# A change to a kernel

A Trainium2 kernel in raw Bass. Each change is traced through the code before it is run; then its result is given, and at the end why.

## The inputs

From the reference program:

~~~python
D_MODEL = 1024
BATCH = 1
SEQ = 256
DEPTH = 1
N_MOD = 6
EPS = 1e-6
GM_CHUNK = 128
GM_HEAD = 128
GM_GROUPS = D_MODEL // GM_HEAD
GM_WIDTH = GM_GROUPS * GM_HEAD
SSM_INNER = 2 * D_MODEL
SSM_HEAD_DIM = 64
SSM_HEADS = SSM_INNER // SSM_HEAD_DIM
SSM_GROUPS = 8
SSM_STATE = 128
SSM_CONV = 4
SSM_CHUNK = 128
CONV_DIM = SSM_INNER + 2 * SSM_GROUPS * SSM_STATE
D_FF = 4 * D_MODEL
IN_SIZES = (GM_WIDTH, GM_WIDTH, SSM_INNER, CONV_DIM, SSM_HEADS, D_MODEL, D_MODEL)
IN_WIDTH = sum(IN_SIZES)
DEPTH_2 = 2
N_MIXERS = 3
D_FF_2 = 2816
LN_EPS = 1e-5
DEEPNORM_ALPHA = (2 * DEPTH_2) ** 0.25
DEEPNORM_BETA = (8 * DEPTH_2) ** -0.25
A_HEADS = 8
A_HEAD_DIM = D_MODEL // A_HEADS
MOBA_BLOCK = 256
MOBA_TOPK = 3
MOBA_Q_CHUNK = 32
REL_BUCKETS = 32
REL_MAX_EXACT = REL_BUCKETS // 2
REL_MAX_DIST = 128
POOL_WINDOWS = (2, 4, 8, 16)
POOL_GROUP = D_MODEL // len(POOL_WINDOWS)
C_HEADS = 4
C_HEAD_DIM = D_MODEL // C_HEADS
C_CONV = 4
C_CHUNK = 64
_drawn_inputs = setup_inputs
def setup_inputs(seed=0):
    out = dict(first_inputs(seed))
    for name, value in second_inputs(seed + 1).items():
        if name != "x":
            out[name + "_2"] = value
    return out
def setup_inputs(seed=0):
    import zlib
    import numpy as np
    out = dict(_drawn_inputs(seed))
    spreads = {}
    factors = {'b_mod': 3.4,
     'gm_norm_w': 22.004,
     'gm_bs': 4.761,
     'conv_b': 8.0,
     'd_skip': 6.682,
     'ssm_norm_w': 6.571,
     'rel_bias_2': 4.799}
    for name, (base, spread) in spreads.items():
        noise = np.random.default_rng([zlib.crc32(name.encode()), seed]).standard_normal(out[name].shape)
        drawn = base * np.exp(spread * noise) if base else spread * noise
        out[name] = jnp.asarray(drawn.astype(out[name].dtype))
    for name, factor in factors.items():
        out[name] = (out[name] * factor).astype(out[name].dtype)
    return out
~~~

## The kernel

This version passes the check below. Parts that the changes do not touch are left out, as marked.

~~~python
import concourse.bass as bass
from concourse import mybir
from contextlib import ExitStack
F32 = mybir.dt.float32
F32R = mybir.dt.float32r
ACT = mybir.ActivationFunctionType
ALU = mybir.AluOpType
AX = mybir.AxisListType
P = 128
T = 256
TT = T // P
D = 1024
KD = D // P
CHUNK = 512
PANEL = 4 * CHUNK
BANKS = 4
RAW = 4
SPLIT = 2
EPS = 1e-6
LN_EPS = 1e-5
ALPHA = (2 * 2) ** 0.25
HEADS = 8
HEAD_DIM = 128
SCALE = HEAD_DIM ** -0.5
SSM_HEADS = 32
HP = 64
SSM_GROUPS = 8
CONV = 4
WINDOWS = (2, 4, 8, 16)
MASKED = -1e30
BIAS_COLS = 2 * T
STAGES = (
# ... lines 33 to 41 left out
INDEX = {s[0]: n for n, s in enumerate(STAGES)}
NORMED = ("out", "ff2", "down0", "att_out", "down1", "down2", "pool_out", "down3")
_ALL = ("mod", "act", "gate", "conv", "mix", "add1", "relu2", "glu", "deep", "keep", "scale")
COUNTED = {
# ... lines 46 to 51 left out
def panels_of(stage):
    name, kb, groups, kind = stage
    return kb * groups // 4
def before(sem, stage):
    return sum(s[2] for s in STAGES[:stage] if s[3] in COUNTED[sem])
FIRST_PANEL = [sum(map(panels_of, STAGES[:n])) for n in range(len(STAGES) + 1)]
FIRST_GROUP = [sum(s[2] for s in STAGES[:n]) for n in range(len(STAGES) + 1)]
PANELS = FIRST_PANEL[-1]
# ... lines 60 to 64 left out
NCOLS = _at
def two_blocks(nc, panels, x_in, c_in, cols_in, heads_in, ws_in, bs_in, wdt_in, rel_in, onehot_in, inv_in,
               skew, out):
    ctx = ExitStack()
    with ctx:
        def sb(name, shape, dt=F32, stack=ctx):
            return stack.enter_context(nc.sbuf_tensor(name, shape, dt))
# ... lines 72 to 75 left out
        XS = sb("XS", [P, KD, 2, T])
# ... lines 77 to 86 left out
        H = sb("H", [P, KD, 2, T], F32R, phase)
# ... lines 88 to 95 left out
        YA = sb("YA", [P, KD, 2, T], F32R, early)
# ... lines 97 to 103 left out
        MX = sb("MX", [P, KD, 2, T], F32R, after_ssd)
# ... lines 105 to 128 left out
        YB = sb("YB", [P, 16, 2, T], F32R, yb_stack)
# ... lines 130 to 134 left out
        HH = sb("HH", [P, 32, 2, T], F32R, mlp)
# ... lines 136 to 145 left out
        PG = sb("PG", [P, KD, 2, T], F32R, pooling)
# ... lines 147 to 155 left out
        banks = ctx.enter_context(nc.psum_tensor("banks", [P, 2 * BANKS, CHUNK], F32))
        def sem(name):
            return ctx.enter_context(nc.semaphore(name))
        loaded = [sem(f"panel_loaded_{r}") for r in range(RAW)]
        panel_hi, panel_lo, panel_used = sem("panel_hi"), sem("panel_lo"), sem("panel_used")
        corrected, summed, activated = sem("corrected"), sem("summed"), sem("activated")
# ... lines 162 to 165 left out
        S = {n: sem(n) for n in (
# ... lines 167 to 169 left out
            "wdt_hi wdt_lo dt_raw dt_corr dt_y dt_exp dt_one dt_ln dt_ea dt_a cum_done cum_got cum_hi cum_lo "
            "cb_done cb_copied cb_masked xt_done xdt_done row_done seg_done exp_done m_done y_done y_skip "
            "y_gated y_sq y_sums y_var y_root y_f y_hi y_lo "
            "rel_loaded rel_masked rev_done rev_copied rev_stored near_loaded "
# ... lines 174 to 181 left out
        def decay(n):
            flat = ev[:, :, :, :].rearrange("p a b t -> p (a b t)")
            return flat[:, n % 2 * 6 * P:(n % 2 + 1) * 6 * P]
        mod_tail = ev[0:2, :, :, :].rearrange("p a b t -> p (a b t)")[:, 12 * P:16 * P]
        def xdt(g, t):
            return XS[:, 4 + 2 * (g % 2) + t, 1, :]
        def stat_bank(stage):
            return 0 if stage is None else BANKS * (FIRST_GROUP[INDEX[stage] + 1] % 2)
        def by_group(t):
            return t.rearrange("p (g b) t -> p g b t", b=BANKS)
        def need(eng, s, value):
            if not (isinstance(value, int) and value <= 0):
                eng.wait_ge(s, value)
        def groups(eng, s, body):
            n = STAGES[s][2]
            if n >= 4 and s:
                with eng.Fori(0, n // 2) as turn:
                    body(2 * turn, 0, turn)
                    body(2 * turn + 1, 1, turn)
                if n % 2:
                    body(n - 1, 0, None)
            else:
                for g in range(n):
                    body(g, g % 2, None)
        def by_bank(s, g):
            return STAGES[s][0] in NORMED and isinstance(g, int) and g == STAGES[s][2] - 1
        def bank_count(s, b):
            return (BANKS - 1) * NORMED.index(STAGES[s][0]) + b + 1
        def split_slot(s, u, p):
            return (FIRST_PANEL[s] + 2 * u + p) % SPLIT
        def ahead(s, g, u, turn, p):
            q = FIRST_PANEL[s] + 2 * g + p + SPLIT
            place = FIRST_PANEL[s] + 2 * u + p + SPLIT
            if turn is None:
                return q, q % RAW, q % SPLIT, q // RAW
            return q, place % RAW, place % SPLIT, turn + place // RAW
        def through(s, g):
            kb = STAGES[s][1]
            return FIRST_PANEL[s] + (2 * g + 2 if kb == 8 else -(-kb * (g + 1) // 4))
        def run(eng, s, split, take_up):
            kb, n = STAGES[s][1:3]
            if kb == 8:
                def body(g, u, turn):
                    split(*ahead(s, g, u, turn, 0))
                    last = isinstance(g, int) and g == n - 1
                    if last:
                        take_up(s, g, (FIRST_GROUP[s] + u) % 2)
                    split(*ahead(s, g, u, turn, 1))
                    if not last:
                        take_up(s, g, (FIRST_GROUP[s] + u) % 2)
                groups(eng, s, body)
                return
            for q in range(FIRST_PANEL[s], FIRST_PANEL[s + 1]):
                a = q + SPLIT
                last = q == FIRST_PANEL[s + 1] - 1
                if a < PANELS and not last:
                    split(a, a % RAW, a % SPLIT, a // RAW)
                for g in range(n):
                    if through(s, g) == q + 1:
                        take_up(s, g, (FIRST_GROUP[s] + g) % 2)
                if a < PANELS and last:
                    split(a, a % RAW, a % SPLIT, a // RAW)
        @block.sync
# ... lines 245 to 252 left out
            def refill(n, r):
                sp.wait_ge(panel_lo, 2 * (RAW * n + r - RAW + 1))
                sp.dma_start(raw[:, r, :], panels[RAW * n + r]).then_inc(loaded[r], 16)
# ... lines 256 to 266 left out
        def _(pool):
# ... lines 268 to 291 left out
            pool.wait_ge(S["rev_stored"], 16)
            pairs = 2 * SSM_GROUPS
            for n in range(pairs + 5):
                if n < pairs and n % 2 == 0:
                    g = n // 2
                    pool.wait_ge(S["cb_copied"], g + 1)
                    both = cb[:, g % 2, :].rearrange("p (a i) -> p a i", i=P)[:, 0:3:2, :]
                    pool.affine_select(out=both, in_=both, compare_op=ALU.is_ge, fill=0.0, base=0,
                                       pattern=[[0, 2], [1, P]], channel_multiplier=-1).then_inc(S["cb_masked"], 1)
                if n < pairs:
                    pool.wait_ge(S["exp_done"], n + 1)
                    pool.wait_ge(S["cb_masked"], n // 2 + 1)
                    two = decay(n).rearrange("p (r i) -> p r i", r=2)
                    pool.tensor_tensor(two, two, cb[:, n // 2 % 2, :].unsqueeze(1).to_broadcast([P, 2, 3 * P]),
                                       ALU.mult).then_inc(S["m_done"], 1)
                if 2 <= n < pairs + 2:
                    m = n - 2
                    pool.wait_ge(S["y_skip"], m + 1)
                    pool.tensor_tensor(xbc[:, m, :], xbc[:, m, :], z_t[:, m, :], ALU.mult).then_inc(S["y_gated"], 1)
                if n >= 6 and n % 2 == 0:
                    g = (n - 6) // 2
                    two = slice(2 * g, 2 * g + 2)
                    pool.wait_ge(S["y_hi"], g + 1)
                    pool.tensor_tensor(YB[:, two, 1, :], xbc[:, two, :], YB[:, two, 0, :], ALU.subtract)\
                        .then_inc(S["y_lo"], 1)
            pool.wait_ge(panel_used, FIRST_PANEL[INDEX["out"]])
            row = HEADS * BIAS_COLS - 1
            skewed = skew.rearrange("q n -> (q n)")[P - 1:P - 1 + P * row].rearrange("(q n) -> q n", n=row)
            for h in range(HEADS):
                pool.dma_start(near[:, h, :], skewed[:, h * BIAS_COLS:h * BIAS_COLS + T]).then_inc(S["near_loaded"], 16)
            pool.wait_ge(panel_used, FIRST_PANEL[INDEX["ff1"]])
            pool.dma_start(inv[:, :, :], inv_in).then_inc(S["inv_loaded"], 16)
            for i in range(5):
# ... lines 325 to 330 left out
        def _(pe):
            def products(group_u, panel_slot, operand, k, starts, stops, chunks=range(4), ready=None, each=None):
# ... lines 333 to 335 left out
                for b, c in order:
                    acc = banks[:, BANKS * group_u + b, :]
                    at = c * CHUNK + b * P
                    kk = k + c - chunks[0]
                    if ready is not None and b == 0:
                        ready(kk + 1)
                    pair = operand[:, kk, :, :].rearrange("p a t -> p (a t)")
                    pe.matmul(acc, w_hi[:, panel_slot, at:at + P], pair,
                              start=starts and c == chunks[0], stop=False)
                    last = pe.matmul(acc[:, 0:T], w_lo[:, panel_slot, at:at + P], pair[:, 0:T],
                                     start=False, stop=stops and c == chunks[-1])
                    if each is not None and b < BANKS - 1 and c == chunks[-1]:
                        last.then_inc(each, 1)
                return last
            def psum_free(s, g):
                need(pe, summed, FIRST_GROUP[s] + g - 1)
            def stage_k8(name, operand, ready=None):
                s = INDEX[name]
                def body(g, u, turn):
                    for p in range(2):
                        pe.wait_ge(panel_lo, 2 * (FIRST_PANEL[s] + 2 * g + p + 1))
                        if p == 0:
                            psum_free(s, g)
                        first = isinstance(g, int) and g == 0
                        products((FIRST_GROUP[s] + u) % 2, split_slot(s, u, p), operand, 4 * p, p == 0, p == 1,
                                 ready=ready if first else None, each=bank_done if p and by_bank(s, g) else None)\
                            .then_inc(panel_used, 1)
                n = STAGES[s][2]
                if ready is None or n < 4:
                    groups(pe, s, body)
                    return
                body(0, 0, None)
                with pe.Fori(0, (n - 1) // 2) as turn:
                    body(2 * turn + 1, 1, turn)
                    body(2 * turn + 2, 0, turn)
                if n % 2 == 0:
                    body(n - 1, 1, None)
            def norm_block(n):
                return lambda k: pe.wait_ge(S["norm_lo"], KD * n + k)
            def operand_of(name, blocks):
                return lambda k: pe.wait_ge(operand_lo, before("operand", INDEX[name]) + -(-k // blocks))
            def stage_long(name, operand, kb, ready):
                s = INDEX[name]
                for q in range(panels_of(STAGES[s])):
                    pe.wait_ge(panel_lo, 2 * (FIRST_PANEL[s] + q + 1))
                    parts = {}
                    for c in range(4):
                        parts.setdefault((4 * q + c) // kb, []).append(c)
                    for g, chunks in parts.items():
                        k = 4 * q + chunks[0] - g * kb
                        if k == 0:
                            psum_free(s, g)
                        if g == 0:
                            ready(k + len(chunks))
                        last = products((FIRST_GROUP[s] + g) % 2, (FIRST_PANEL[s] + q) % SPLIT, operand, k,
                                        k == 0, k + len(chunks) == kb, chunks=chunks,
                                        each=bank_done if k + len(chunks) == kb and by_bank(s, g) else None)
                    last.then_inc(panel_used, 1)
            def mod_panel(s, g, p, acc):
                q = FIRST_PANEL[s] + 2 * g + p
                pe.wait_ge(panel_lo, 2 * (q + 1))
                if p == 0:
                    psum_free(s, g)
                for c in range(4):
                    w = slice(c * CHUNK, c * CHUNK + CHUNK)
                    pe.matmul(acc, c_r[:, 4 * p + c, :], w_hi[:, q % SPLIT, w], start=p == 0 and c == 0, stop=False)
                    last = pe.matmul(acc, c_r[:, 4 * p + c, :], w_lo[:, q % SPLIT, w], start=False,
                                     stop=p == 1 and c == 3)
                last.then_inc(panel_used, 1)
            def mod_columns(rows, to, n):
                for m in range(n):
                    last = pe.matmul(to[:, m:m + 1], rows[0:2, m * P:m * P + P], ones[0:2, 0:1], start=True, stop=True)
                last.then_inc(S["mod_cols"], 1)
            def stats(n, mean, stage=None):
                for m in range(KD):
                    pe.wait_ge(S["squares"], KD * n + m + 1)
                    rhs = XS[:, m, :, :].rearrange("p a t -> p (a t)") if mean else sq[:, m, :]
                    b = stat_bank(stage)
                    to = banks[:, b, :] if mean else banks[:, b, T:2 * T]
                    last = pe.matmul(to, mean_w[:, :], rhs, start=m == 0, stop=m == KD - 1)
                last.then_inc(S["stat_sums"], 1)
            def bias_rows():
                pe.wait_ge(S["rel_loaded"], 32)
                pe.wait_ge(S["rel_masked"], 1)
                for h in range(HEADS):
                    if h >= 2:
                        pe.wait_ge(S["rev_copied"], h - 1)
                    pe.matmul(banks[:, 1 + h % 2, :], rel[0:33, h:h + 1].to_broadcast([33, P]), onehot[:, :],
                              start=True, stop=True).then_inc(S["rev_done"], 1)
            pe.wait_ge(S["consts_ready"], 7)
            stats(0, False)
            bias_rows()
            pe.wait_ge(S["rev_copied"], HEADS)
            pe.wait_ge(S["c_lo"], 1)
            for g in range(4):
                for p in range(2):
                    mod_panel(0, g, p, banks[:, BANKS * (g % 2), :])
            pe.wait_ge(summed, 4)
            mod_columns(mod_row, banks[:, 7, 0:16], 16)
            stage_k8("u", H, norm_block(0))
            for name in ("v", "gate_a", "gate_b"):
                stage_k8(name, H)
            pe.wait_ge(summed, FIRST_GROUP[INDEX["branch_gm"]])
            stats(1, False)
            for m in range(KD):
# ... lines 441 to 452 left out
                    to = banks[:, (5, 6, 7, 0)[m // 2], (m % 2 * TT + t) * P:(m % 2 * TT + t + 1) * P]
                    pe.matmul(to, v_nat[:, m, t, :], ws[:, m, :], start=True, stop=False)
                    last = pe.matmul(to, ones[0:1, :], bs[0:1, m * P:m * P + P], start=False, stop=True)
                if m % 2:
                    last.then_inc(S["sgu_mix"], 1)
            stage_k8("branch_gm", YA, lambda k: pe.wait_ge(S["sgu_lo"], 4))
            stage_k8("xbc", H)
            stage_k8("z", H)
            pe.wait_ge(summed, FIRST_GROUP[INDEX["mod_rest"]])
            pe.wait_ge(S["wdt_lo"], 1)
            for t in range(TT):
                acc = banks[:, 4, t * 64:t * 64 + 64]
                for k in range(KD):
                    pe.matmul(acc, H[:, k, 0, t * P:t * P + P], wdt_r[:, k, :, :].rearrange("p a h -> p (a h)"),
                              start=k == 0, stop=False)
                    last = pe.matmul(acc[:, 0:32], H[:, k, 1, t * P:t * P + P], wdt_r[:, k, 0, :],
                                     start=False, stop=k == KD - 1)
            last.then_inc(S["dt_raw"], 1)
            a_v = dtv[:, 3, :, :]
            pe.wait_ge(S["dt_a"], 1)
            pe.matmul(banks[:, 5, 0:32], tri[:, :], a_v[:, 0, :], start=True, stop=True)
            pe.matmul(banks[:, 5, 32:64], ones[:, :], a_v[:, 0, :], start=True, stop=False)
            pe.matmul(banks[:, 5, 32:64], tri[:, :], a_v[:, 1, :], start=False, stop=True)
            pe.matmul(banks[0:32, 6, 0:P], a_v[:, 0, :], tri[:, :], start=True, stop=True)
            pe.matmul(banks[0:32, 6, P:T], a_v[:, 0, :], ones[:, :], start=True, stop=False)
            pe.matmul(banks[0:32, 6, P:T], a_v[:, 1, :], tri[:, :], start=False, stop=True)\
                .then_inc(S["cum_done"], 1)
            B = xbc[:, 16:24, :]
            C = xbc[:, 24:32, :]
            rest = INDEX["mod_rest"]
            def rest_columns(g):
                pe.wait_ge(summed, FIRST_GROUP[rest] + g + 1)
                mod_columns(mod_tail, banks[:, 1, 3 * P + 4 * g:3 * P + 4 * g + 4], 4)
            def scores_and_tokens(g):
                if g:
                    pe.wait_ge(S["cb_copied"], g)
                    rest_columns(g - 1)
                pe.matmul(banks[:, 1, 0:T], B[:, g, 0:P], C[:, g, :], start=True, stop=True)
                pe.matmul(banks[:, 1, T:3 * P], B[:, g, P:T], C[:, g, P:T], start=True, stop=True)\
                    .then_inc(S["cb_done"], 1)
                if g:
                    pe.wait_ge(S["xdt_done"], 2 * g)
                for t in range(TT):
                    for m in range(2):
                        last = pe.transpose(banks[:, 2, (2 * t + m) * P:(2 * t + m + 1) * P],
                                            xbc[:, 2 * g + m, t * P:t * P + P], ident[:, :])
                last.then_inc(S["xt_done"], 1)
            def decay_rows(n):
                if n >= 2:
                    pe.wait_ge(S["seg_done"], 4 * (n - 1))
                for r in range(2):
                    h = 2 * n + r
                    pick = ident_r[:, h:h + 1].to_broadcast([32, P])
                    pe.matmul(banks[:, 3 + n % 2, r * T:r * T + T], pick, cum_r[:, 0, :], start=True, stop=False)
                    last = pe.matmul(banks[:, 3 + n % 2, r * T:r * T + T], pick, cum_r[:, 1, :], start=False, stop=True)
                last.then_inc(S["row_done"], 1)
            def head_outputs(n):
                g = n // 2
                pe.wait_ge(S["m_done"], n + 1)
                pe.wait_ge(S["xdt_done"], 2 * (g + 1))
                if n >= 2:
                    pe.wait_ge(S["y_skip"], n - 1)
                m_of = decay(n)
                for r in range(2):
                    to = banks[HP * r:HP * r + HP, 5 + n % 2, 0:T]
                    cut = slice((n % 2 * 2 + r) * HP, (n % 2 * 2 + r + 1) * HP)
                    pe.matmul(to, xdt(g, 0)[:, cut], m_of[:, r * 3 * P:r * 3 * P + T], start=True, stop=False)
                    last = pe.matmul(to[:, P:T], xdt(g, 1)[:, cut], m_of[:, r * 3 * P + T:(r + 1) * 3 * P],
                                     start=False, stop=True)
                last.then_inc(S["y_done"], 1)
            def group_sums(g):
                pe.wait_ge(S["y_sq"], 2 * (g + 1))
                if g:
                    pe.wait_ge(S["y_var"], g)
                for m in range(2):
                    last = pe.matmul(banks[:, 7, 0:T], gmean_w[:, :], sq[:, 2 * (g % 2) + m, :],
                                     start=m == 0, stop=m == 1)
                last.then_inc(S["y_sums"], 1)
            pe.wait_ge(S["cum_lo"], 1)
            pe.wait_ge(S["cum_got"], 1)
            pe.wait_ge(S["ident_r_ready"], 1)
            pairs = 2 * SSM_GROUPS
            for n in range(pairs + 3):
                if n < pairs and n % 2 == 0:
                    scores_and_tokens(n // 2)
                if n < pairs:
                    decay_rows(n)
                    mod_panel(rest, n // 2, n % 2, banks[:, 0, :])
                if 0 < n <= pairs:
                    head_outputs(n - 1)
                if n >= 4 and n % 2 == 0:
                    group_sums((n - 4) // 2)
            pe.wait_ge(S["cb_copied"], SSM_GROUPS)
            rest_columns(SSM_GROUPS - 1)
            pe.wait_ge(S["mod_ready"], 2)
            stage_long("branch_ssm", YB, 16, lambda k: pe.wait_ge(S["y_lo"], k // 2))
            stage_k8("out", MX, operand_of("branch_ssm", 4))
            stats(2, False, "out")
            stage_k8("ff1", H, norm_block(1))
            stage_long("ff2", HH, 32, operand_of("ff1", 4))
            stats(3, False, "ff2")
            norm = [4]
            def feed_forward(i):
                stage_k8(f"gu{i}", H, norm_block(norm[0] - 2))
                stage_long(f"down{i}", HH, 22, operand_of(f"gu{i}", 2))
                stats(norm[0], True, f"down{i}")
                norm[0] += 1
            feed_forward(0)
            stage_k8("qkv", H, norm_block(norm[0] - 2))
            pe.wait_ge(summed, FIRST_GROUP[INDEX["att_out"]])
            for h in range(HEADS):
                for t in range(TT):
                    last = pe.transpose(banks[:, h // 2, (h % 2 * TT + t) * P:(h % 2 * TT + t + 1) * P],
                                        qkv[:, 16 + h, t * P:t * P + P], ident[:, :])
                if h % 2:
                    last.then_inc(S["vt_done"], 1)
            def att_scores(h):
                if h >= 2:
                    pe.wait_ge(S["s_max"], h - 1)
                to = banks[:, 4 + h % 2, :]
                pe.matmul(to[:, 0:P], qkv[:, h, 0:P], qkv[:, 8 + h, 0:P], start=True, stop=True)
                pe.matmul(to[:, P:3 * P], qkv[:, h, P:T], qkv[:, 8 + h, :], start=True, stop=True)\
                    .then_inc(S["s_done"], 1)
            def att_transpose(h):
                pe.wait_ge(S["p_norm"], h + 1)
                if h >= 1:
                    pe.wait_ge(S["pt_copied"], h)
                for n in range(3):
                    last = pe.transpose(banks[:, 6, n * P:n * P + P], probs[:, h % 2, n * P:n * P + P], ident[:, :])
                last.then_inc(S["pt_done"], 1)
            def att_values(h):
                pe.wait_ge(S["pt_copied"], h + 1)
                if h >= 1:
                    pe.wait_ge(S["o_copied"], h)
                pe.matmul(banks[:, 7, 0:T], v_tok[:, 0, h * P:h * P + P], probs_t[:, h % 2, 0:T], start=True, stop=False)
                pe.matmul(banks[:, 7, P:T], v_tok[:, 1, h * P:h * P + P], probs_t[:, h % 2, T:3 * P],
                          start=False, stop=True).then_inc(S["o_done"], 1)
# ... lines 590 to 604 left out
            s = INDEX["pool_group"]
            pe.wait_ge(panel_lo, 2 * (FIRST_PANEL[s] + 1))
            pe.wait_ge(summed, FIRST_GROUP[s])
            for m in range(KD):
                if m % 4 == 0:
                    pe.wait_ge(S["pool_lo"], m // 4 + 1)
                for k in range(2):
                    at = (m // 2) * CHUNK + k * T + (m % 2) * P
                    pair = PG[:, m // 2 * 2 + k, :, :].rearrange("p a t -> p (a t)")
                    acc = banks[:, BANKS * ((FIRST_GROUP[s] + m // 4) % 2) + m % 4, :]
                    pe.matmul(acc, w_hi[:, FIRST_PANEL[s] % SPLIT, at:at + P], pair, start=k == 0, stop=False)
                    last = pe.matmul(acc[:, 0:T], w_lo[:, FIRST_PANEL[s] % SPLIT, at:at + P], pair[:, 0:T],
                                     start=False, stop=k == 1)
            last.then_inc(panel_used, 1)
            stage_k8("pool_out", H, operand_of("pool_group", 4))
            stats(norm[0], True, "pool_out")
# ... lines 621 to 623 left out
        def _(act):
            def split(q, r, sl, turn):
                act.wait_ge(loaded[r], 16 * turn + 16)
                need(act, panel_used, q - SPLIT + 1)
                for half in range(2):
                    w = slice(half * PANEL // 2, (half + 1) * PANEL // 2)
                    act.activation(w_hi[:, sl, w], raw[:, r, w], ACT.Copy).then_inc(panel_hi, 1)
            def square(s, g, b):
                if b < BANKS - 1:
                    act.wait_ge(bank_x, bank_count(s, b))
                else:
                    act.wait_ge(posted, before("posted", s) + g + 1)
                act.activation(sq[:, BANKS * g + b, :], xb[:, BANKS * g + b, :], ACT.Square).then_inc(S["squares"], 1)
            def correction(s, g, G):
                kind = STAGES[s][3]
                if kind in ("act", "conv"):
                    need(act, activated, before("activated", s) + g - 1)
                elif kind in ("gate", "add1", "deep"):
                    need(act, posted, before("posted", s) + g - 1)
                elif kind in COUNTED["operand"]:
                    need(act, operand_lo, before("operand", s) + g - 1)
                elif kind == "keep":
                    need(act, summed, FIRST_GROUP[s] + g - 1)
                if by_bank(s, g):
                    for b in range(BANKS):
                        if b < BANKS - 1:
                            act.wait_ge(bank_done, bank_count(s, b))
                        else:
                            act.wait_ge(panel_used, through(s, g))
                        act.activation(ev[:, G, b, :], banks[:, BANKS * G + b, T:CHUNK], ACT.Copy)\
                            .then_inc(bank_corr if b < BANKS - 1 else corrected, 1)
                        if b:
                            square(s, g, b - 1)
                    square(s, g, BANKS - 1)
                    return
                act.wait_ge(panel_used, through(s, g))
                act.activation(ev[:, G, :, :], banks[:, BANKS * G:BANKS * G + BANKS, T:CHUNK], ACT.Copy)\
                    .then_inc(corrected, 1)
            def stage(name, post):
                def take_up(s, g, G):
                    if STAGES[s][3] != "mod":
                        correction(s, g, G)
                        post(s, g, G)
                run(act, INDEX[name], split, take_up)
            def nothing(s, g, G):
                pass
            def activate_into(func, dest):
                def post(s, g, G):
                    act.wait_ge(summed, FIRST_GROUP[s] + g + 1)
                    act.activation(by_group(dest[:, :, :])[:, g, :, :], ev[:, G, :, :], func).then_inc(activated, 1)
                return post
            def v_post(s, g, G):
                activate_into(ACT.Gelu_apprx_tanh, v_t)(s, g, G)
                act.wait_ge(activated, before("activated", s) + g + 1)
                act.activation(by_group(sq)[:, g, :, :], by_group(v_t[:, :, :])[:, g, :, :], ACT.Square)\
                    .then_inc(S["squares"], BANKS)
            def conv_first_tap(s, g, G):
                act.wait_ge(summed, FIRST_GROUP[s] + g + 1)
                for b in range(BANKS):
                    last = act.activation(ev[:, G, b, :], pad[:, b, 0:T], ACT.Identity, bias=conv_b[:, g, b:b + 1],
                                          scale=conv_w[:, g, CONV * b:CONV * b + 1])
                last.then_inc(S["conv_first"], 1)
            def conv_silu(s, g, G):
                act.wait_ge(posted, before("posted", s) + g + 1)
                act.activation(by_group(xbc[:, :, :])[:, g, :, :], ev[:, G, :, :], ACT.Silu).then_inc(activated, 1)
            def round_into(dest, blocks=BANKS):
                view = dest[:, :, 0, :].rearrange("p (g b) t -> p g b t", b=blocks)
                def post(s, g, G):
                    act.wait_ge(posted, before("posted", s) + g + 1)
                    act.activation(view[:, g, :, :], ev[:, G, 0:blocks, :], ACT.Copy).then_inc(operand_hi, 1)
                return post
            def glu_post(s, g, G):
                act.wait_ge(summed, FIRST_GROUP[s] + g + 1)
                act.activation(ev[:, G, 0:2, :], ev[:, G, 0:2, :], ACT.Silu).then_inc(activated, 1)
                round_into(HH, 2)(s, g, G)
            def squares_post(s, g, G):
                if by_bank(s, g):
                    return
                act.wait_ge(posted, before("posted", s) + g + 1)
                act.activation(by_group(sq)[:, g, :, :], by_group(xb)[:, g, :, :], ACT.Square)\
                    .then_inc(S["squares"], BANKS)
            act.wait_ge(S["tiny_set"], 1)
            def load_table(func):
                act.activation(tiny[:, 1:2], tiny[:, 0:1], func).then_inc(act_step, 1)
            def root(n):
                load_table(ACT.Sqrt)
                act.wait_ge(S["stat_var"], n + 1)
                act.activation(st[:, 1, :], st[:, 1, :], ACT.Sqrt).then_inc(S["stat_root"], 1)
            def norm_rounded(k, src, bias):
                for m in range(KD):
                    act.wait_ge(S["norm_y"], KD * k + m + 1)
                    if bias is None:
                        ins = act.activation(H[:, m, 0, :], src[:, m, :], ACT.Copy)
                    else:
                        ins = act.activation(H[:, m, 0, :], src[:, m, :], ACT.Identity, bias=bias[:, m:m + 1])
                    ins.then_inc(S["norm_hi"], 1)
# ... lines 720 to 755 left out
            G = FIRST_GROUP[s] % 2
            def conv_body(g, u, turn, silu=True):
                split(*ahead(s, g, u, turn, 0))
                split(*ahead(s, g, u, turn, 1))
                correction(s, g, (G + u) % 2)
                conv_first_tap(s, g, (G + u) % 2)
                if silu:
                    conv_silu(s, g - 1, (G + u + 1) % 2)
# ... lines 764 to 784 left out
            for n in range(pairs + 5):
                if n < pairs and n % 2 == 0:
                    g = n // 2
                    act.wait_ge(S["cb_done"], g + 1)
                    if g >= 2:
                        act.wait_ge(S["m_done"], 2 * (g - 1))
                    act.activation(cb[:, g % 2, :], banks[:, 1, 0:3 * P], ACT.Copy).then_inc(S["cb_copied"], 1)
                if n < pairs:
                    act.wait_ge(S["seg_done"], 4 * (n + 1))
# ... lines 794 to 820 left out
            def layer_norm(last=False):
                root(norms[0] + 1)
                if not last:
                    at = COLS["ln_b"] + KD * (norms[0] - 3)
                    norm_rounded(norms[0], xb, cols[:, at:at + KD])
                norms[0] += 1
            def feed_forward(i, last=False):
                load_table(ACT.Silu)
                stage(f"gu{i}", glu_post)
                stage(f"down{i}", squares_post)
                layer_norm(last)
# ... lines 832 to 869 left out
        def _(vec):
            steps = [0]
            def step(ins):
                steps[0] += 1
                ins.then_inc(vec_step, 1)
                vec.wait_ge(vec_step, steps[0])
            def mark(ins):
                steps[0] += 1
                ins.then_inc(vec_step, 1)
            def split(q, r, sl, turn):
                for half in range(2):
                    w = slice(half * PANEL // 2, (half + 1) * PANEL // 2)
                    vec.wait_ge(panel_hi, 2 * q + half + 1)
                    vec.tensor_tensor(w_lo[:, sl, w], raw[:, r, w], w_hi[:, sl, w], ALU.subtract).then_inc(panel_lo, 1)
            def take_sum(s, g, G, dest=None):
                vec.wait_ge(corrected, before("corrected", s) + g + 1)
                to = ev[:, G, :, :] if dest is None else dest
                vec.tensor_tensor(to, banks[:, BANKS * G:BANKS * G + BANKS, 0:T], ev[:, G, :, :], ALU.add)\
                    .then_inc(summed, 1)
            def own_sum(s, g):
                vec.wait_ge(summed, FIRST_GROUP[s] + g + 1)
            def bank_post(s, g, G, b, new_x):
                last = b == BANKS - 1
                e = ev[:, G, b, :]
                if last:
                    vec.wait_ge(corrected, before("corrected", s) + g + 1)
                else:
                    vec.wait_ge(bank_corr, bank_count(s, b))
                vec.tensor_tensor(e, banks[:, BANKS * G + b, 0:T], e, ALU.add).then_inc(summed if last else bank_sum, 1)
                if last:
                    own_sum(s, g)
                else:
                    vec.wait_ge(bank_sum, bank_count(s, b))
                new_x(BANKS * g + b, e).then_inc(posted if last else bank_x, 1)
            def stage(name, post, dest=None):
                def take_up(s, g, G):
                    if STAGES[s][3] == "mod":
                        vec.wait_ge(panel_used, through(s, g))
                        vec.tensor_copy(dest[0:2, g, :], banks[0:2, BANKS * G, :]).then_inc(summed, 1)
                        return
                    take_sum(s, g, G, None if dest is None else by_group(dest[:, :, :])[:, g, :, :])
                    post(s, g, G)
                run(vec, INDEX[name], split, take_up)
            def nothing(s, g, G):
                pass
            def lo_into(dest, blocks=BANKS):
                view = dest.rearrange("p (g b) a t -> p g b a t", b=blocks)
                def post(s, g, G):
                    vec.wait_ge(operand_hi, before("operand", s) + g + 1)
                    vec.tensor_tensor(view[:, g, :, 1, :], ev[:, G, 0:blocks, :], view[:, g, :, 0, :], ALU.subtract)\
                        .then_inc(operand_lo, 1)
                return post
            def glu_post(s, g, G):
                vec.wait_ge(activated, before("activated", s) + g + 1)
                vec.scalar_tensor_tensor(ev[:, G, 0:2, :], ev[:, G, 0:2, :], 0.5, ev[:, G, 2:4, :], ALU.mult, ALU.mult)\
                    .then_inc(posted, 1)
                lo_into(HH[:, 0:22, :, :], 2)(s, g, G)
            def relu2_post(s, g, G):
                own_sum(s, g)
                vec.scalar_tensor_tensor(ev[:, G, :, :], ev[:, G, :, :], 0.0, ev[:, G, :, :], ALU.max, ALU.mult)\
                    .then_inc(posted, 1)
                lo_into(HH[:, :, :, :])(s, g, G)
            def deep_x(m, e):
                return vec.scalar_tensor_tensor(xb[:, m, :], xb[:, m, :], ALPHA, e, ALU.mult, ALU.add)
            def gated_x(col):
                def new_x(m, e):
                    return vec.scalar_tensor_tensor(xb[:, m, :], e, mod[:, col + m:col + m + 1], xb[:, m, :],
                                                    ALU.mult, ALU.add)
                return new_x
            def stage_x(name, new_x, biased=0):
                def take_up(s, g, G):
                    if biased:
                        vec.wait_ge(S["norm_x"], KD * biased)
                    if by_bank(s, g):
                        for b in range(BANKS):
                            bank_post(s, g, G, b, new_x)
                        return
                    take_sum(s, g, G)
                    own_sum(s, g)
                    for b in range(BANKS):
                        last = new_x(BANKS * g + b, ev[:, G, b, :])
                    last.then_inc(posted, 1)
                run(vec, INDEX[name], split, take_up)
            def gate_post(s, g, G):
                own_sum(s, g)
                a = by_group(gate_a[:, :, :])[:, g, :, :]
                vec.tensor_tensor(a, a, ev[:, G, :, :], ALU.mult).then_inc(posted, 1)
            def mix_post(s, g, G):
                own_sum(s, g)
                e = ev[:, G, :, :]
                step(vec.tensor_tensor(e, e, by_group(gate_b[:, :, :])[:, g, :, :], ALU.mult))
                vec.tensor_tensor(e, e, by_group(gate_a[:, :, :])[:, g, :, :], ALU.add).then_inc(posted, 1)
                lo_into(MX[:, :, :, :])(s, g, G)
            def scale_post(s, g, G):
                own_sum(s, g)
                for b in range(BANKS):
                    at = COLS["pool_scale"] + BANKS * g + b
                    last = vec.tensor_scalar(ev[:, G, b, :], ev[:, G, b, :], cols[:, at:at + 1], None, ALU.mult)
                last.then_inc(posted, 1)
                lo_into(H[:, :, :, :])(s, g, G)
            def variance(n, mean, eps, stage=None):
                vec.wait_ge(S["stat_sums"], n + 1)
                b = stat_bank(stage)
                if mean:
                    step(vec.tensor_copy(st[:, 0, :], banks[:, b, 0:T]))
                    step(vec.tensor_tensor(st[:, 3, :], st[:, 0, :], st[:, 0, :], ALU.mult))
                    step(vec.tensor_tensor(st[:, 1, :], banks[:, b, T:2 * T], st[:, 3, :], ALU.subtract))
                    vec.tensor_scalar(st[:, 1, :], st[:, 1, :], 0.0, eps, ALU.max, ALU.add).then_inc(S["stat_var"], 1)
                else:
                    vec.tensor_scalar(st[:, 1, :], banks[:, b, T:2 * T], eps, None, ALU.add).then_inc(S["stat_var"], 1)
            def inverse_root(n, mean=False):
                vec.wait_ge(S["stat_root"], n + 1)
                step(vec.reciprocal(st[:, 2, :], st[:, 1, :]))
                if mean:
                    step(vec.scalar_tensor_tensor(st[:, 3, :], st[:, 0, :], -1.0, st[:, 2, :], ALU.mult, ALU.mult))
            def over_blocks(row):
                return row.unsqueeze(1).to_broadcast([P, BANKS, T])
            def apply_norm(k, dest, scale, bias, mean, operand=True):
                def scaled(m):
                    vec.scalar_tensor_tensor(dest[:, m, :], xb[:, m, :], scale[:, m:m + 1], st[:, 2, :], ALU.mult,
                                             ALU.mult).then_inc(S["norm_scaled" if mean else "norm_y"], 1)
                def centred(m):
                    vec.wait_ge(S["norm_scaled"], KD * (k - 3) + m + 1)
                    vec.scalar_tensor_tensor(dest[:, m, :], st[:, 3, :], scale[:, m:m + 1], dest[:, m, :], ALU.mult,
                                             ALU.add).then_inc(S["norm_y"], 1)
                def lo(m):
                    vec.wait_ge(S["norm_hi"], KD * k + m + 1)
                    if bias is None:
                        ins = vec.tensor_tensor(H[:, m, 1, :], dest[:, m, :], H[:, m, 0, :], ALU.subtract)
                    else:
                        ins = vec.scalar_tensor_tensor(H[:, m, 1, :], dest[:, m, :], bias[:, m:m + 1], H[:, m, 0, :],
                                                       ALU.add, ALU.subtract)
                    ins.then_inc(S["norm_lo"], 1)
                def biased(m):
                    vec.wait_ge(S["norm_y"], KD * k + m + 1)
                    vec.tensor_scalar(dest[:, m, :], dest[:, m, :], bias[:, m:m + 1], None, ALU.add)\
                        .then_inc(S["norm_x"], 1)
                for m in range(KD + 2):
                    if m < KD:
                        scaled(m)
                    if mean and 1 <= m <= KD:
                        centred(m - 1)
                    if m >= 2:
                        (lo if operand else biased)(m - 2)
            def mod_taken(n, taken, first, count, scales):
                vec.wait_ge(S["mod_cols"], 1 if n == 1 else 1 + SSM_GROUPS)
                step(vec.tensor_tensor(mod[:, first:first + count], taken,
                                       cols[:, COLS["b_mod"] + first:COLS["b_mod"] + first + count], ALU.add))
                vec.tensor_scalar(mod[:, scales:scales + 8], mod[:, scales:scales + 8], 1.0, None, ALU.add)\
                    .then_inc(S["mod_ready"], 1)
                vec.wait_ge(S["mod_ready"], n)
# ... lines 1021 to 1058 left out
            def conv_post(s, g, G):
                own_sum(s, g)
                vec.wait_ge(S["conv_first"], g + 1)
                for tap in range(1, CONV):
                    if tap > 1:
                        vec.wait_ge(S["conv_tap"], (CONV - 2) * g + tap - 1)
                    for b in range(BANKS):
                        w = conv_w[:, g, CONV * b + tap:CONV * b + tap + 1]
                        last = vec.scalar_tensor_tensor(ev[:, G, b, :], pad[:, b, tap:tap + T], w, ev[:, G, b, :],
                                                        ALU.mult, ALU.add)
                    last.then_inc(S["conv_tap"] if tap < CONV - 1 else posted, 1)
            def conv_take_up(s, g, G):
                vec.wait_ge(posted, before("posted", s) + g)
                take_sum(s, g, G, pad[:, :, CONV - 1:CONV - 1 + T])
                conv_post(s, g, G)
            run(vec, INDEX["xbc"], split, conv_take_up)
            stage("z", nothing)
            vec.wait_ge(S["wdt_hi"], 1)
            vec.tensor_tensor(wdt_r[:, :, 1, :], wdt[:, :, :], wdt_r[:, :, 0, :], ALU.subtract).then_inc(S["wdt_lo"], 1)
            scratch, y_v, dt_v, a_v, ncum = (dtv[:, n, :, :] for n in range(5))
            vec.wait_ge(S["dt_corr"], 1)
            step(vec.tensor_tensor(y_v, banks[:, 4, 0:P].rearrange("p (t a h) -> p t a h", t=TT, a=2)[:, :, 0, :],
                                   scratch, ALU.add))
            step(vec.tensor_tensor(y_v, y_v, heads[:, 0, :].unsqueeze(1).to_broadcast([P, TT, 32]), ALU.add))
            vec.scalar_tensor_tensor(scratch, y_v, -1.0, y_v, ALU.mult, ALU.min).then_inc(S["dt_y"], 1)
            vec.wait_ge(S["dt_exp"], 1)
            vec.tensor_scalar(scratch, scratch, 1.0, None, ALU.add).then_inc(S["dt_one"], 1)
            vec.wait_ge(S["dt_ln"], 1)
            step(vec.scalar_tensor_tensor(dt_v, y_v, 0.0, scratch, ALU.max, ALU.add))
            vec.wait_ge(S["dt_ea"], 1)
            vec.scalar_tensor_tensor(a_v, dt_v, -1.0, ea[:, :].unsqueeze(1).to_broadcast([P, TT, 32]),
                                     ALU.mult, ALU.mult).then_inc(S["dt_a"], 1)
            vec.wait_ge(S["cum_done"], 1)
            vec.tensor_scalar(ncum, banks[:, 5, 0:64].rearrange("p (t h) -> p t h", t=TT), -1.0, None, ALU.mult)\
                .then_inc(S["cum_got"], 1)
            vec.wait_ge(S["cum_hi"], 1)
            vec.tensor_tensor(cum_r[:, 1, :], banks[0:32, 6, 0:T], cum_r[:, 0, :], ALU.subtract)\
                .then_inc(S["cum_lo"], 1)
            vec.wait_ge(S["cum_got"], 1)
            pairs = 2 * SSM_GROUPS
            rest = INDEX["mod_rest"]
            for n in range(pairs + 5):
                if 2 <= n <= pairs and n % 2 == 0:
                    g = n // 2 - 1
                    vec.wait_ge(panel_used, FIRST_PANEL[rest] + n)
                    if g:
                        vec.wait_ge(S["mod_cols"], 1 + g)
                    vec.tensor_copy(mod_tail, banks[0:2, 0, :]).then_inc(summed, 1)
                if n < pairs and n % 2 == 0:
                    g = n // 2
                    vec.wait_ge(S["xt_done"], g + 1)
                    if g >= 2:
                        vec.wait_ge(S["y_done"], 2 * (g - 1))
                    for t in range(TT):
                        vec.tensor_tensor(xdt(g, t).rearrange("p (h d) -> p h d", h=4),
                                          banks[:, 2, t * T:t * T + T].rearrange("p (h d) -> p h d", h=4),
                                          dtv[:, 2, t, 4 * g:4 * g + 4].unsqueeze(2).to_broadcast([P, 4, HP]),
                                          ALU.mult).then_inc(S["xdt_done"], 1)
                if n < pairs:
                    vec.wait_ge(S["row_done"], n + 1)
                    if n >= 2:
                        vec.wait_ge(S["y_done"], n - 1)
                    for r in range(2):
                        h = 2 * n + r
                        for t, (at, size) in enumerate(((0, T), (T, P))):
                            vec.tensor_scalar(decay(n)[:, 3 * P * r + at:3 * P * r + at + size],
                                              banks[:, 3 + n % 2, r * T + t * P:r * T + T],
                                              ncum[:, t, h:h + 1], 0.0, ALU.add, ALU.min).then_inc(S["seg_done"], 1)
                if 2 <= n <= pairs + 1:
                    m = n - 2
                    at = COLS["d_skip"] + m
                    vec.wait_ge(S["y_done"], m + 1)
                    vec.scalar_tensor_tensor(xbc[:, m, :], xbc[:, m, :], cols[:, at:at + 1],
                                             banks[:, 5 + m % 2, 0:T], ALU.mult, ALU.add).then_inc(S["y_skip"], 1)
                if n >= 4 and n % 2 == 0 and n < pairs + 4:
                    g = (n - 4) // 2
                    vec.wait_ge(S["y_sums"], g + 1)
                    vec.tensor_scalar(st[:, g % 2, :], banks[:, 7, 0:T], EPS, None, ALU.add).then_inc(S["y_var"], 1)
                if 5 <= n < pairs + 5 and n % 2 == 1:
                    g = (n - 5) // 2
                    vec.wait_ge(S["y_root"], g + 1)
                    step(vec.reciprocal(st[:, 2 + g % 2, :], st[:, g % 2, :]))
                    for m in (2 * g, 2 * g + 1):
                        at = COLS["ssm_norm"] + m
                        vec.scalar_tensor_tensor(xbc[:, m, :], xbc[:, m, :], cols[:, at:at + 1], st[:, 2 + g % 2, :],
                                                 ALU.mult, ALU.mult).then_inc(S["y_f"], 1)
                if n < pairs:
                    q = FIRST_PANEL[rest] + n + SPLIT
                    split(q, q % RAW, q % SPLIT, q // RAW)
            mod_taken(2, banks[:, 1, 3 * P:3 * P + 32], 16, 32, 32)
            stage("branch_ssm", mix_post)
            stage_x("out", gated_x(16))
            variance(2, False, EPS, "out")
            inverse_root(2)
            apply_norm(1, ev8, mod[:, 32:40], mod[:, 24:32], False)
            stage("ff1", relu2_post)
            stage_x("ff2", gated_x(40))
            variance(3, False, EPS, "ff2")
            inverse_root(3)
            apply_norm(2, xb, cols[:, COLS["final"]:COLS["final"] + KD], None, False)
            norms = [3]
            def layer_norm(stage_name, i, last=False):
                k = norms[0]
                at = KD * i
                variance(k + 1, True, LN_EPS, stage_name)
                inverse_root(k + 1, True)
                apply_norm(k, xb, cols[:, COLS["ln_g"] + at:COLS["ln_g"] + at + KD],
                           cols[:, COLS["ln_b"] + at:COLS["ln_b"] + at + KD], True, not last)
                norms[0] += 1
            def feed_forward(i, ln, last=False):
                stage(f"gu{i}", glu_post)
                stage_x(f"down{i}", deep_x, norms[0] - 3)
                layer_norm(f"down{i}", ln, last)
            feed_forward(0, 0)
            stage("qkv", nothing, qkv)
            vec.wait_ge(S["near_loaded"], 16 * HEADS)
            for h in range(HEADS + 4):
                if h < HEADS:
                    vec.wait_ge(S["s_done"], h + 1)
                    if h >= 2:
                        vec.wait_ge(S["pt_done"], h - 1)
                    b = banks[:, 4 + h % 2, :]
                    pr = probs[:, h % 2, :]
# ... lines 1182 to 1243 left out
def kernel(**inputs):
# ... lines 1245 to 1248 left out
    def chunks(w):
        k, n = w.shape
        return w.reshape(k // P, P, n // CHUNK, CHUNK).transpose(2, 0, 1, 3).reshape(-1, P, CHUNK)
    def glu_chunks(w):
        k, n = w.shape
        return chunks(w.reshape(k, 2, n // 2 // T, T).transpose(0, 2, 1, 3).reshape(k, n))
# ... lines 1255 to 1267 left out
    def columns(a):
        return a.reshape(-1, P).T
# ... lines 1270 to 1298 left out
    args = [nc.dram_tensor(n, a.shape, F32, kind="ExternalInput").ap() for n, a in arrays.items()]
    args.append(nc.dram_tensor("bias_rows", (P, HEADS * BIAS_COLS), F32).ap())
    args.append(nc.dram_tensor("out_t", (P, KD, T), F32, kind="ExternalOutput").ap())
# ... lines 1302 to 1305 left out
~~~

## The check

Each version is built for the chip and then run in the instruction-level simulator with its race detector on. The run must end, and the outputs must be finite and agree with the reference within bounds. A version can fail by a data race, a semaphore race, a deadlock, NaN or inf, wrong values, a read of memory that it has not written, or a refusal by the build. The simulator fills memory that was never written with NaN and refuses most reads of bytes that still belong to an earlier tile.

## Change 1, to the kernel above

~~~diff
--- before.py
+++ after.py
@@ -395,7 +395,7 @@
                 q = FIRST_PANEL[s] + 2 * g + p
                 pe.wait_ge(panel_lo, 2 * (q + 1))
                 if p == 0:
-                    psum_free(s, g)
+                    need(pe, summed, FIRST_GROUP[s] + g - (0 if s else 1))
                 for c in range(4):
                     w = slice(c * CHUNK, c * CHUNK + CHUNK)
                     pe.matmul(acc, c_r[:, 4 * p + c, :], w_hi[:, q % SPLIT, w], start=p == 0 and c == 0, stop=False)
@@ -486,7 +486,6 @@
             def scores_and_tokens(g):
                 if g:
                     pe.wait_ge(S["cb_copied"], g)
-                    rest_columns(g - 1)
                 pe.matmul(banks[:, 1, 0:T], B[:, g, 0:P], C[:, g, :], start=True, stop=True)
                 pe.matmul(banks[:, 1, T:3 * P], B[:, g, P:T], C[:, g, P:T], start=True, stop=True)\
                     .then_inc(S["cb_done"], 1)
@@ -537,6 +536,9 @@
                     scores_and_tokens(n // 2)
                 if n < pairs:
                     decay_rows(n)
+                    if n % 2 and n > 1:
+                        pe.wait_ge(S["cb_copied"], n // 2 + 1)
+                        rest_columns(n // 2 - 1)
                     mod_panel(rest, n // 2, n % 2, banks[:, 0, :])
                 if 0 < n <= pairs:
                     head_outputs(n - 1)
@@ -1098,12 +1100,6 @@
             pairs = 2 * SSM_GROUPS
             rest = INDEX["mod_rest"]
             for n in range(pairs + 5):
-                if 2 <= n <= pairs and n % 2 == 0:
-                    g = n // 2 - 1
-                    vec.wait_ge(panel_used, FIRST_PANEL[rest] + n)
-                    if g:
-                        vec.wait_ge(S["mod_cols"], 1 + g)
-                    vec.tensor_copy(mod_tail, banks[0:2, 0, :]).then_inc(summed, 1)
                 if n < pairs and n % 2 == 0:
                     g = n // 2
                     vec.wait_ge(S["xt_done"], g + 1)
@@ -1142,6 +1138,12 @@
                         at = COLS["ssm_norm"] + m
                         vec.scalar_tensor_tensor(xbc[:, m, :], xbc[:, m, :], cols[:, at:at + 1], st[:, 2 + g % 2, :],
                                                  ALU.mult, ALU.mult).then_inc(S["y_f"], 1)
+                if n < pairs and n % 2:
+                    g = n // 2
+                    vec.wait_ge(panel_used, FIRST_PANEL[rest] + n + 1)
+                    if g:
+                        vec.wait_ge(S["mod_cols"], 1 + g)
+                    vec.tensor_copy(mod_tail, banks[0:2, 0, :]).then_inc(summed, 1)
                 if n < pairs:
                     q = FIRST_PANEL[rest] + n + SPLIT
                     split(q, q % RAW, q % SPLIT, q // RAW)
~~~

### Trace

1. Hunks in order.
 - `mod_panel`: the p==0 wait becomes `summed >= FIRST_GROUP[s] + g - (0 if s else 1)`; it touches the accumulator bank.
 - `scores_and_tokens`: `rest_columns(g - 1)` is removed (a `summed` wait, matmuls reading `mod_tail` into bank 1, a `mod_cols` increment).
 - PE loop: at odd n > 1 it waits `cb_copied >= n//2+1`, then runs `rest_columns(n//2 - 1)`.
 - Vector loop: the bank 0 to `mod_tail` copy leaves the top of even n.
 - Vector loop: the copy reappears at odd n, before `split`, with waits on `panel_used` and `mod_cols`.

2. First wait. For s = 0 the value is g-1, identical to `psum_free`, and banks 0 and 4 alternate there. For `mod_rest`, write F for FIRST_GROUP[rest]. Every group uses bank 0. Group 0 waits F, group 1 waits F+1, group 7 waits F+7. Could group g overwrite bank 0 before group g-1 is copied? The copy's `summed` increment for g-1 brings the count to F+g, so p==0 is held until that read completes. Second panels accumulate into the same bank, and no intervening printed matmul of this loop targets bank 0: the others use 1, 2, 3/4, 5/6 and 7.

3. Count of column products. Odd n = 3, 5, 15 gives groups 0, 1, 6; the trailing `rest_columns(SSM_GROUPS - 1)` gives 7. All eight occur once, at columns 3P+4g. `mod_cols` starts at 1 and ends at 9, matching `1 + SSM_GROUPS` in `mod_taken`.

4. Vector copies: n = 1, 3, 15 give g = 0, 1, 7, eight in all. With base R = FIRST_PANEL[rest], the waits are `panel_used` R+2, R+4, R+16, exactly after both panels of the group. Is each row then complete? The increment sits on the last matmul of the panel, and matmuls complete in program order.

5. `mod_tail` reuse. The copy at n = 3 waits `mod_cols >= 2`, raised by `rest_columns(0)` at PE n = 3. At n = 15 it waits 8, raised by columns of group 6. In the other direction, `rest_columns(0)` waits `summed >= F+1`, from vector n = 1; `rest_columns(7)` waits F+8, from n = 15. Both hazards have a wait.

6. The first copy is now earlier, n = 1. Could the scalar engine still be reading `ev` from z? `mod_tail` is flat 12P:16P, the last half of ev[:,1]. `decay(0)` and `decay(1)` write 0:12P before this copy, including the first half of ev[:,1], after waits for row_done, reached through dt_raw, dt_corr, dt_exp and cum. The full-group scalar reads of ev[:,1] must be over for those writes too. The code after z in the scalar engine is partly left out, but the printed dt chain precedes every such write. The decay slices stop at 12P, so the tail stays disjoint.

7. Bank 1 sharing. Scores fill 0:3P; the scalar engine copies them out. At PE n = 3 scores(1) was issued at n = 2, and `cb_copied >= 2` means that its read is done before `rest_columns(0)` writes. At n = 15 the wait is 8, after scores(7). The next scores(g) waits `cb_copied >= g`, and no scalar read is open. Do the columns' `start=True` matmuls hurt the scores? They clear bits, not data, according to the Trainium skill's PSUM page, and no group is open in bank 1. Earlier columns likewise survive later scores, which address 0:3P.

8. Cycle search. PE n = 3 needs `cb_copied` 2, from scalar n = 2. That needs scores(1), already issued, and scalar n = 1 finished. A split there for panel R+3 needs `panel_used` R+2, given by PE n = 1. For g = 7, scalar n = 14 also needs `m_done` 12, produced by pool n = 11. Part of the scalar loop is left out, so its statistic waits are not all readable; the y chain visible on vector and pool trails by two to five trips, behind PE 15.

9. Vector n = 3 needs `panel_used` R+4, hence PE n = 3: `summed` F+1 from vector n = 1 and `panel_lo` for R+3 from the split at vector n = 1. Both precede. PE n = 4 then needs `summed` F+2 from vector n = 3, whose earlier waits are row_done 4, y_done 3 at most and statistics of earlier groups; none needs PE 4. The split that follows on vector already needed panel R+3 consumed through `panel_hi`, so the new position adds no backward edge. At n = 15 the same holds, y_done reaching 15 from PE n = 15's `head_outputs(14)`; before it, PE waits `m_done` 15, pool trip 14.

10. That last edge is checked: vector n = 15 wants y_done m+1 = 14, not 15, which `head_outputs(13)` gives at PE n = 14. Either way no loop closes.

11. Operands: the copy is still PSUM fp32 to SBUF fp32 on two partitions, the same shape, and the matmuls are unchanged. After the loop PE waits `summed` F+8 before `branch_ssm`, and `mod_ready` 2 protects the vector read of bank 1.

12. The riskiest new access is group g's start into bank 0 beside the vector read of group g-1; `need(pe, summed, FIRST_GROUP[s] + g - (0 if s else 1))` closes it. No fault was found, with residual doubt in the left-out scalar loop. The forecast is a pass.

Verdict before the run: it passes the check (chance of passing: 93 in 100).

### Result

The version passed the check.

## Why change 1 passed

A near version failed with a data race:

~~~text
PsumBankConflict: PSUM bank conflict (core 0): PE WRITE(banks) and the earlier DVE READ(banks) both use PSUM bank 0, partitions 0-31, and nothing orders them: the earlier instruction is DVE instruction #297 and engine PE is only synchronized with DVE instructions through #292.
Prior Instruction I-9492 : DVE TensorCopy wait:S[panel_used]>=54 out=[dt.float32@ev_set+1536:[[2048, 2], [1, 512]]] in=[dt.float32@banks_set:[[4096, 2], [1, 512]]]  update:S[summed]++1
[cut]
~~~

From that version to this one:

~~~diff
--- before.py
+++ after.py
@@ -396,5 +396,5 @@
                 pe.wait_ge(panel_lo, 2 * (q + 1))
                 if p == 0:
-                    psum_free(s, g)
+                    need(pe, summed, FIRST_GROUP[s] + g - (0 if s else 1))
                 for c in range(4):
                     w = slice(c * CHUNK, c * CHUNK + CHUNK)
~~~

The weak place is bank 0, which every `mod_rest` group shares: `mod_panel(rest, n // 2, n % 2, banks[:, 0, :])`. Before the change, `scores_and_tokens(g)` ran `rest_columns(g - 1)`, whose `summed` wait for `FIRST_GROUP[rest] + g` happened to precede group g's first matmul. The change moves that call to odd n, after the even trip that starts group g.

With `psum_free`, group g would wait only for F+g-1 (F = `FIRST_GROUP[rest]`), the copy of group g-2. The new `need(pe, summed, FIRST_GROUP[s] + g - (0 if s else 1))` waits for F+g, so group g-1's copy has finished.

The near version differs only in that line. Its message names a DVE TensorCopy reading bank 0 into `ev_set+1536`, which is `mod_tail` (12P), and a PE write that nothing orders after it. The PE instruction is cut; it is likely group g's first matmul at even n. The copy waits `panel_used` >= 54, likely group 0's, since the stage table is left out.

The rule comes from code and message: a reader of a bank and quadrant must be ordered before another engine's next write there. The PSUM page adds that engines sharing a bank and quadrant at once collide. The mod stage (s = 0) alternates banks 0 and 4, so g-1 suffices there.

On a chip. No chip run of this version is shown, and a pass in the simulator leaves that open.

The trace in hindsight. Step 2 decided it: group 1 waits F+1, group 7 waits F+7, each after the previous group's copy. The result settles the doubt about the left-out scalar loop in steps 6, 8 and 12 for this simulator run only.

Step 9 is false at "y_done reaching 15 from PE n = 15's `head_outputs(14)`": at vector n = 15 both y_done waits are 14, met by `head_outputs(13)` at PE n = 14, as step 10 corrects. Its "statistics of earlier groups" is also false for vector n = 3: `y_sums` waits begin at n = 4 and `y_root` waits at n = 5. Neither error opens a cycle. Step 9's point that the following split already required panel R+3 consumed is sound: that split is for R+5.

To carry over. When a call holding a semaphore wait moves later, list which subsequent writes on that engine relied on it, especially where a one-group-late wait made for two alternating PSUM banks serves a stage that reuses one bank.
